# A change to a kernel

A Trainium2 kernel in Tile. Each change is traced through the code before it is run; then its result is given, and at the end why.

## The inputs

From the reference program:

~~~python
D_MODEL = 1024
BATCH = 1
SEQ = 1024
DEPTH = 1
HEAD_DIM = 64
N_Q_HEADS = 8
N_KV_HEADS = 2
WINDOW = 128
ATT_BLOCK = 128
N_BUCKETS = 32
MAX_DISTANCE = 128
REC_HEADS = 4
REC_KEY_DIM = 128
REC_VAL_DIM = 128
REC_CHUNK = 64
D_FF = 2816
PLE_DIM = 256
EPS = 1e-6
ATT_Q_W = N_Q_HEADS * HEAD_DIM
ATT_KV_W = N_KV_HEADS * HEAD_DIM
REC_K_W = REC_HEADS * REC_KEY_DIM
REC_V_W = REC_HEADS * REC_VAL_DIM
IN_W = ATT_Q_W + 2 * ATT_KV_W + 2 * REC_K_W + 2 * REC_V_W + 2 * D_MODEL
kernel_name = "hybrid_swa_hgrn2_macaron_block"
_drawn_inputs = setup_inputs
def setup_inputs(seed: int = 0) -> dict:
    key = jax.random.key(seed)
    ks = jax.random.split(key, 24)
    f32 = jnp.float32
    def nrm(k, shape, scale):
        return jax.random.normal(k, shape, f32) * scale
    def gain(k, shape):
        return 1.0 + 0.05 * jax.random.normal(k, shape, f32)
    return {
        "x": nrm(ks[0], (BATCH, SEQ, D_MODEL), 1.0),
        "p": nrm(ks[1], (DEPTH, BATCH, SEQ, PLE_DIM), 1.0),
        "rel_bias": nrm(ks[2], (N_BUCKETS, N_Q_HEADS), 0.5),
        "lb_param": nrm(ks[3], (DEPTH + 1, REC_K_W), 1.0),
        "norm_ffn1": gain(ks[4], (DEPTH, D_MODEL)),
        "w_ffn1_in": nrm(ks[5], (DEPTH, D_MODEL, 2 * D_FF), D_MODEL ** -0.5),
        "w_ffn1_out": nrm(ks[6], (DEPTH, D_FF, D_MODEL), D_FF ** -0.5),
        "norm_mix": gain(ks[7], (DEPTH, D_MODEL)),
        "w_in": nrm(ks[8], (DEPTH, D_MODEL, IN_W), D_MODEL ** -0.5),
        "attn_sinks": nrm(ks[9], (DEPTH, N_Q_HEADS), 1.0),
        "rec_norm": gain(ks[10], (DEPTH, REC_VAL_DIM)),
        "w_att_proj": nrm(ks[11], (DEPTH, ATT_Q_W, D_MODEL), ATT_Q_W ** -0.5),
        "w_rec_proj": nrm(ks[12], (DEPTH, REC_V_W, D_MODEL), REC_V_W ** -0.5),
        "w_out": nrm(ks[13], (DEPTH, D_MODEL, D_MODEL), D_MODEL ** -0.5),
        "norm_ffn2": gain(ks[14], (DEPTH, D_MODEL)),
        "w_ffn2_in": nrm(ks[15], (DEPTH, D_MODEL, 2 * D_FF), D_MODEL ** -0.5),
        "w_ffn2_out": nrm(ks[16], (DEPTH, D_FF, D_MODEL), D_FF ** -0.5),
        "norm_ple": gain(ks[17], (DEPTH, D_MODEL)),
        "w_ple_gate": nrm(ks[18], (DEPTH, D_MODEL, D_MODEL), D_MODEL ** -0.5),
        "w_ple_proj": nrm(ks[19], (DEPTH, PLE_DIM, D_MODEL), PLE_DIM ** -0.5),
        "norm_final": gain(ks[20], (D_MODEL,)),
    }
def setup_inputs(seed=0):
    import zlib
    import numpy as np
    out = dict(_drawn_inputs(seed))
    spreads = {}
    factors = {'norm_ffn1': 2.678,
     'attn_sinks': 8.0,
     'rec_norm': 3.9,
     'norm_ffn2': 3.284,
     'norm_ple': 54.312,
     'rel_bias': 3.733}
    for name, (base, spread) in spreads.items():
        noise = np.random.default_rng([zlib.crc32(name.encode()), seed]).standard_normal(out[name].shape)
        drawn = base * np.exp(spread * noise) if base else spread * noise
        out[name] = __import__('jax').numpy.asarray(drawn.astype(out[name].dtype))
    for name, factor in factors.items():
        out[name] = (out[name] * factor).astype(out[name].dtype)
    return out
~~~

## The kernel

This version passes the check below.

~~~python
from contextlib import ExitStack
import concourse.bass as bass
import concourse.tile as tile
from concourse import bass_utils, mybir
from concourse._compat import with_exitstack
F32 = mybir.dt.float32
F32R = mybir.dt.float32r
I32 = mybir.dt.int32
AF = mybir.ActivationFunctionType
ALU = mybir.AluOpType
AX = mybir.AxisListType
P = 128
T = 1024
HB = 512
D = 1024
DC = D // P
DFF = 2816
FC = DFF // P
PLE = 256
EPS = 1e-6
NEG = -1e30
ATT_SCALE = 64 ** -0.5
C_AQ, C_AK, C_AV, C_RQ, C_RF, C_RI, C_RG, C_GA, C_GB = 0, 512, 640, 768, 1280, 1792, 2304, 2816, 3840
NB = T // P
HALVES = (slice(0, HB), slice(HB, T))
R_FFN1, R_MIX, R_FFN2, R_PLE, R_FINAL, R_LB0, R_LB1, R_REC = 0, 8, 16, 24, 32, 40, 44, 48
N_ROWS = 49
@with_exitstack
def kernel_body(ctx: ExitStack, tc: tile.TileContext, x, p, rel_bias, lb_param, norm_ffn1, w_ffn1_in,
                      w_ffn1_out, norm_mix, w_in, attn_sinks, rec_norm, w_att_proj, w_rec_proj, w_out,
                      norm_ffn2, w_ffn2_in, w_ffn2_out, norm_ple, w_ple_gate, w_ple_proj, norm_final,
                      c_ident, c_onehot, c_negrow, c_levels, out):
    nc = tc.nc
    const = ctx.enter_context(tc.tile_pool(name="const", bufs=1))
    blk_pool = ctx.enter_context(tc.tile_pool(name="blk", bufs=38))
    stage = ctx.enter_context(tc.tile_pool(name="stage", bufs=3))
    scr_pool = ctx.enter_context(tc.tile_pool(name="scr", bufs=5))
    small = ctx.enter_context(tc.tile_pool(name="small", bufs=3))
    psum = ctx.enter_context(tc.tile_pool(name="psum", bufs=8, space=bass.MemoryType.PSUM))
    dram = ctx.enter_context(tc.tile_pool(name="dram", bufs=1, space=bass.MemoryType.DRAM))
    def blk(dt=F32, name="blk"):
        return blk_pool.tile([P, T], dt, name=name, tag="blk")
    def scr(name="scr"):
        return scr_pool.tile([P, HB], F32, name=name, tag="scr")
    def bank():
        return psum.tile([P, HB], F32, name="ps", tag="ps")
    def f32(t):
        return t.bitcast(F32)
    ident = const.tile([P, P], F32, name="ident")
    nc.sync.dma_start(ident, c_ident)
    levels = const.tile([P, 7 * 64], I32, name="levels")
    ones = const.tile([P, 1], F32, name="ones")
    nc.vector.memset(ones, 1.0)
    def split(src, dt_hi, dt_lo, hi_eng=None, lo_eng=None):
        (hi_eng or nc.scalar.copy)(dt_hi, src)
        (lo_eng or nc.vector).tensor_sub(dt_lo, src, f32(dt_hi))
    def load_w(src, kc):
        raw = stage.tile([P, kc * P], F32, name="wraw", tag="wraw")
        if callable(src):
            src(raw)
        else:
            nc.sync.dma_start(raw.rearrange("p (k c) -> p k c", c=P), src)
        hi = stage.tile([P, kc * P], F32R, name="whi", tag="whi")
        lo = stage.tile([P, kc * P], F32R, name="wlo", tag="wlo")
        split(raw, hi, lo)
        return hi, lo
    def passes(w, k, xhi, xlo):
        wh = w[0][:, k * P:(k + 1) * P]
        wl = w[1][:, k * P:(k + 1) * P]
        return (wh, xhi[k]), (wh, xlo[k]), (wl, xhi[k])
    side = []
    def side_step():
        if side:
            side[0][0] -= 1
            if side[0][0] == 0:
                side.pop(0)[1]()
    def gemm_steps(w, kc, xhi, xlo, ps):
        for k in range(kc):
            for n, (wk, xk) in enumerate(passes(w, k, xhi, xlo)):
                for b in range(2):
                    nc.tensor.matmul(ps[b], wk, xk[:, HALVES[b]], start=(k == 0 and n == 0),
                                     stop=(k == kc - 1 and n == 2))
            side_step()
            yield
    def gemm(src, kc, xhi, xlo):
        w = load_w(src, kc)
        ps = [bank(), bank()]
        for _ in gemm_steps(w, kc, xhi, xlo, ps):
            pass
        return ps
    def cols(w, c, n=P, k0=0, kc=DC):
        return w[k0 * P:(k0 + kc) * P, c:c + n].rearrange("(k p) c -> p k c", p=P)
    def stats(acc, n_feat, nt=NB):
        ps = bank()
        for t in range(nt):
            nc.tensor.matmul(ps[:, t:t + 1], acc[:, t * P:(t + 1) * P], ones, start=True, stop=True)
        v = small.tile([P, nt], F32, name="st_v", tag="st_v")
        nc.vector.tensor_scalar(v, ps[:, 0:nt], 1.0 / n_feat, EPS, ALU.mult, ALU.add)
        s = small.tile([P, nt], F32, name="st_s", tag="st_s")
        nc.scalar.activation(s, v, AF.Sqrt)
        r = small.tile([P, nt], F32, name="st_r", tag="st_r")
        nc.vector.reciprocal(r, s)
        for _ in range(1):
            r2 = small.tile([P, nt], F32, name="st_r2", tag="st_r2")
            nc.vector.tensor_mul(r2, r, r)
            nc.vector.tensor_mul(r2, r2, v)
            nc.vector.tensor_scalar(r2, r2, -0.5, 1.5, ALU.mult, ALU.add)
            rn = small.tile([P, nt], F32, name="st_r", tag="st_r")
            nc.vector.tensor_mul(rn, r, r2)
            r = rn
        return r
    def bcast(r, name):
        rb = blk(name=name)
        for b in range(2):
            ps = bank()
            for t in range(4):
                nc.tensor.transpose(ps[:, t * P:(t + 1) * P], r[:, 4 * b + t:4 * b + t + 1].to_broadcast([P, P]),
                                    ident)
            nc.scalar.copy(rb[:, HALVES[b]], ps)
        return rb
    R = {}
    def stats_later(acc, name):
        def first():
            R["r"] = stats(acc, D)
        def second():
            R["rstd"] = bcast(R["r"], "rstd")
        side.extend([[4, first], [3, second]])
    def add_square(acc, h, c):
        if c == 0:
            nc.scalar.activation(acc, h, AF.Square)
        else:
            for sl in HALVES:
                sq = scr("sq")
                nc.scalar.activation(sq, h[:, sl], AF.Square)
                nc.gpsimd.tensor_add(acc[:, sl], acc[:, sl], sq)
    def prep(h, gcol, name):
        hi = blk(F32R, name + "h")
        lo = blk(F32R, name + "l")
        for sl in HALVES:
            nc.scalar.activation(hi[:, sl], h[:, sl], AF.Copy, scale=gcol)
            nc.vector.scalar_tensor_tensor(lo[:, sl], h[:, sl], gcol, f32(hi)[:, sl], ALU.mult, ALU.subtract)
        return hi, lo
    rows = const.tile([64, P], F32, name="rows")
    nc.sync.dma_start(rows[R_FFN1:R_FFN1 + DC, :], norm_ffn1.rearrange("o (c q) -> (o c) q", q=P))
    xcol = []
    for c in range(DC):
        r = blk(name="xcol")
        for b in range(2):
            nc.sync.dma_start(r[:, HALVES[b]].rearrange("p (t q) -> p t q", q=P),
                              x[0, HALVES[b], c * P:(c + 1) * P].rearrange("(t p) q -> p t q", p=P))
        xcol.append(r)
    for r0, src in ((R_MIX, norm_mix), (R_FFN2, norm_ffn2), (R_PLE, norm_ple)):
        nc.scalar.dma_start(rows[r0:r0 + DC, :], src.rearrange("o (c q) -> (o c) q", q=P))
    nc.scalar.dma_start(rows[R_FINAL:R_FINAL + DC, :], norm_final.rearrange("(c q) -> c q", q=P))
    nc.scalar.dma_start(rows[R_LB0:R_LB0 + 8, :], lb_param.rearrange("l (c q) -> (l c) q", q=P))
    nc.scalar.dma_start(rows[R_REC:R_REC + 1, :], rec_norm)
    pcol = const.tile([P, N_ROWS], F32, name="pcol")
    def gain(r, c):
        return pcol[:, r + c:r + c + 1]
    ps = bank()
    nc.tensor.transpose(ps[:, 0:DC], rows[0:DC, :], ident[0:DC, 0:DC])
    nc.vector.tensor_copy(pcol[:, 0:DC], ps[:, 0:DC])
    hT = []
    acc = blk(name="acc")
    xg = []
    for c in range(DC):
        h = blk(name="hT")
        hi = blk(F32R, "xgh")
        lo = blk(F32R, "xgl")
        for b, sl in enumerate(HALVES):
            ps = bank()
            for t in range(4):
                nc.tensor.transpose(ps[:, t * P:(t + 1) * P], xcol[c][:, (4 * b + t) * P:(4 * b + t + 1) * P], ident)
            nc.scalar.activation(hi[:, sl], ps, AF.Copy, scale=gain(R_FFN1, c))
            nc.vector.scalar_tensor_tensor(lo[:, sl], ps, gain(R_FFN1, c), f32(hi)[:, sl], ALU.mult, ALU.subtract)
            (nc.vector.tensor_copy if b else nc.scalar.copy)(h[:, sl], ps)
        hT.append(h)
        xg.append((hi, lo))
    def first_stats():
        for c in range(DC):
            add_square(acc, hT[c], c)
    def first_acc():
        R["r"] = stats(acc, D)
    def first_rstd():
        R["rstd"] = bcast(R["r"], "rstd")
    side.extend([[6, first_stats], [9, first_acc], [1, first_rstd]])
    def small_params():
        ps = bank()
        nc.tensor.transpose(ps[:, 0:N_ROWS], rows[0:N_ROWS, :], ident[0:N_ROWS, 0:N_ROWS])
        nc.vector.tensor_copy(pcol[:, DC:], ps[:, DC:N_ROWS])
    sinks = const.tile([P, 8], F32, name="sinks")
    lb = const.tile([P, 4], F32, name="lb")
    lb1 = const.tile([P, 4], F32, name="lb1")
    reld = dram.tile([8, P * 384], F32, name="reld")
    def parameters():
        small_params()
        nc.scalar.dma_start(levels, c_levels)
        rel_t = const.tile([32, 8], F32, name="rel_t")
        nc.scalar.dma_start(rel_t, rel_bias)
        onehot = blk(name="onehot")
        nc.scalar.dma_start(onehot[0:32, 0:384], c_onehot)
        nc.scalar.dma_start(onehot[0:8, 384:768], c_negrow)
        nc.scalar.dma_start(sinks, attn_sinks.to_broadcast([P, 8]))
        ps = bank()
        nc.tensor.matmul(ps[0:8, 0:384], rel_t, onehot[0:32, 0:384], start=True, stop=True)
        relrow = small.tile([8, 384], F32, name="relrow", bufs=1)
        nc.vector.tensor_add(relrow, ps[0:8, 0:384], onehot[0:8, 384:768])
        nc.scalar.dma_start(reld.rearrange("h (r k) -> h r k", k=384),
                            relrow.rearrange("h (o k) -> h o k", o=1).to_broadcast([8, P, 384]))
        lbm = small.tile([P, 4], F32, name="lbm", bufs=1)
        nc.vector.tensor_max(lbm, pcol[:, R_LB0:R_LB0 + 4], pcol[:, R_LB1:R_LB1 + 4])
        lbe = small.tile([P, 2, 4], F32, name="lbe", bufs=1)
        for j, r in enumerate((R_LB0, R_LB1)):
            nc.vector.tensor_sub(lbe[:, j, :], pcol[:, r:r + 4], lbm)
        nc.scalar.activation(lbe, lbe, AF.Exp)
        lbs = small.tile([P, 4], F32, name="lbs", bufs=1)
        nc.vector.tensor_add(lbs, lbe[:, 0, :], lbe[:, 1, :])
        nc.vector.reciprocal(lbs, lbs)
        nc.vector.tensor_mul(lb, lbe[:, 0, :], lbs)
        nc.vector.tensor_scalar(lb1, lb, -1.0, 1.0, ALU.mult, ALU.add)
    side.append([20, parameters])
    GROUPS = (6, 6, 5, 5)
    def swiglu(hT, xg, w_up, w_down, next_row, after):
        xhi = [a for a, _ in xg]
        xlo = [a for _, a in xg]
        f0 = 0
        nxt = []
        acc = None
        for gi, gn in enumerate(GROUPS):
            ghi, glo = [], []
            for f in range(f0, f0 + gn):
                wg = load_w(cols(w_up, f * P), DC)
                wu = load_w(cols(w_up, DFF + f * P), DC)
                pg, pu = [bank(), bank()], [bank(), bank()]
                sg = gemm_steps(wg, DC, xhi, xlo, pg)
                su = gemm_steps(wu, DC, xhi, xlo, pu)
                if f == 0:
                    for _ in zip(sg, su):
                        pass
                for _ in sg:
                    pass
                for _ in su:
                    pass
                gh, gl = blk(F32R, "gh"), blk(F32R, "gl")
                for b, sl in enumerate(HALVES):
                    a = scr("a")
                    nc.vector.tensor_mul(a, pg[b], R["rstd"][:, sl])
                    nc.scalar.activation(a, a, AF.Silu)
                    u = scr("u")
                    nc.vector.tensor_mul(u, pu[b], R["rstd"][:, sl])
                    nc.gpsimd.tensor_mul(a, a, u)
                    nc.scalar.copy(gh[:, sl], a)
                    nc.vector.tensor_sub(gl[:, sl], a, f32(gh)[:, sl])
                ghi.append(gh)
                glo.append(gl)
            last = gi == len(GROUPS) - 1
            for c in range(DC):
                ps = gemm(cols(w_down, c * P, P, f0, gn), gn, ghi, glo)
                for b, sl in enumerate(HALVES):
                    nc.vector.scalar_tensor_tensor(hT[c][:, sl], ps[b], 0.5, hT[c][:, sl], ALU.mult, ALU.add)
                if last:
                    if acc is None:
                        acc = blk(name="acc")
                    nxt.append(prep(hT[c], gain(next_row, c), "xg"))
                    add_square(acc, hT[c], c)
                    after(c)
            f0 += gn
        return nxt, acc
    hspill = dram.tile([DC, P, T], F32, name="hspill")
    def spill(c):
        nc.sync.dma_start(hspill[c], hT[c])
    xg, acc = swiglu(hT, xg, w_ffn1_in[0], w_ffn1_out[0], R_MIX, spill)
    stats_later(acc, "mix")
    W = w_in[0]
    xhi = [a for a, _ in xg]
    xlo = [a for _, a in xg]
    tasks = {}
    queue = []
    def proj_task(src, name):
        w = load_w(src, DC)
        ps = [bank(), bank()]
        yield from gemm_steps(w, DC, xhi, xlo, ps)
        o = blk(name=name)
        for b, sl in enumerate(HALVES):
            nc.vector.tensor_mul(o[:, sl], ps[b], R["rstd"][:, sl])
        tasks[name] = o
    def gate_task(j, c):
        w = load_w(cols(W, (C_GA, C_GB)[j] + c * P), DC)
        ps = [bank(), bank()]
        yield from gemm_steps(w, DC, xhi, xlo, ps)
        for b, sl in enumerate(HALVES):
            o = scr("gl")
            nc.vector.tensor_mul(o, ps[b], R["rstd"][:, sl])
            nc.sync.dma_start(gspill[j, c, :, sl], o)
    def pump(n):
        while n and queue:
            try:
                next(queue[0])
                n -= 1
            except StopIteration:
                queue.pop(0)
    def need(name):
        while name not in tasks:
            pump(1)
        return tasks.pop(name)
    def to_tok(src, name):
        o = blk(name=name)
        for b in range(2):
            ps = bank()
            for t in range(4):
                c = 4 * b + t
                nc.tensor.transpose(ps[:, t * P:(t + 1) * P], src[:, c * P:(c + 1) * P], ident)
            nc.scalar.copy(o[:, HALVES[b]], ps)
        return o
    def load_aq(i):
        def load(raw):
            rv = raw.rearrange("p (k j c) -> p k j c", j=2, c=64)
            for j in range(2):
                nc.sync.dma_start(rv[:, :, j, :], cols(W, C_AQ + (4 * j + i) * 64, 64))
        return load
    gspill = dram.tile([2, DC, P, T], F32, name="gspill")
    gates = [gate_task(j, c) for c in range(DC) for j in range(2)]
    def head_tasks(hh):
        return [proj_task(cols(W, c0 + hh * P), f"{n}{hh}")
                for n, c0 in (("ri", C_RI), ("rf", C_RF), ("rq", C_RQ), ("rg", C_RG))]
    queue += [proj_task(cols(W, C_AV), "av"), proj_task(load_aq(0), "aq0"), proj_task(cols(W, C_AK), "ak")]
    queue += [proj_task(load_aq(i), f"aq{i}") for i in range(1, 4)]
    queue += head_tasks(0) + gates[:6]
    for hh in range(1, 4):
        queue += head_tasks(hh)
    queue += gates[6:]
    bias = [blk(name="bias") for _ in range(2)]
    for j in range(2):
        src = bass.AP(reld.tensor, reld.offset + j * 4 * P * 384 + 127, [[383, P], [P * 384, 4], [1, 256]])
        nc.scalar.dma_start(bias[j].rearrange("p (h k) -> p h k", k=256), src)
    avT = need("av")
    aq = {0: need("aq0")}
    av = to_tok(avT, "av")
    ak = need("ak")
    def attention(i, u, q, dst):
        n0 = 2 * u
        s = blk(name="s")
        sv = s.rearrange("p (j n k) -> p j n k", j=2, n=2)
        for j in range(2):
            ps = bank()
            rows_ = slice(64 * j, 64 * j + 64)
            for m in range(2):
                n = n0 + m
                k0 = max(n - 1, 0) * P
                k1 = (n + 1) * P
                off = m * 256 + 256 - (k1 - k0)
                nc.tensor.matmul(ps[:, off:(m + 1) * 256], q[rows_, n * P:(n + 1) * P], ak[rows_, k0:k1],
                                 start=True, stop=True)
            bj = bias[j][:, i * 256:(i + 1) * 256]
            pv = ps.rearrange("p (n k) -> p n k", n=2)
            if n0 == 0:
                nc.vector.memset(sv[:, j, 0, 0:P], NEG)
                nc.vector.scalar_tensor_tensor(sv[:, j, 0, P:], pv[:, 0, P:], ATT_SCALE, bj[:, P:],
                                               ALU.mult, ALU.add)
                nc.vector.scalar_tensor_tensor(sv[:, j, 1, :], pv[:, 1, :], ATT_SCALE, bj, ALU.mult, ALU.add)
            else:
                nc.vector.scalar_tensor_tensor(
                    sv[:, j], pv, ATT_SCALE, bj.rearrange("p (o k) -> p o k", o=1).to_broadcast([P, 2, 256]),
                    ALU.mult, ALU.add)
        sink = sinks[:, i:i + 5:4].rearrange("p (j o) -> p j o", o=1).to_broadcast([P, 2, 2])
        m4 = small.tile([P, 2, 2], F32, name="m4", tag="m4")
        nc.vector.tensor_reduce(m4, sv, AX.X, ALU.max)
        nc.vector.tensor_max(m4, m4, sink)
        d4 = small.tile([P, 2, 2], F32, name="d4", tag="d4")
        nc.vector.tensor_sub(d4, sink, m4)
        nm4 = small.tile([P, 2, 2], F32, name="nm4", tag="nm4")
        nc.vector.tensor_scalar_mul(nm4, m4, -1.0)
        den = small.tile([P, 2, 2], F32, name="den", tag="den")
        for j in range(2):
            for m in range(2):
                nc.scalar.activation(sv[:, j, m, :], sv[:, j, m, :], AF.Exp, bias=nm4[:, j, m:m + 1],
                                     accum_out=den[:, j, m:m + 1])
        nc.scalar.activation(d4, d4, AF.Exp)
        nc.vector.tensor_add(den, den, d4)
        nc.vector.reciprocal(den, den)
        nc.vector.tensor_tensor(
            out=s.rearrange("p (a k) -> p a k", k=256), in0=s.rearrange("p (a k) -> p a k", k=256),
            in1=den.rearrange("p j (n o) -> p (j n) o", o=1).to_broadcast([P, 4, 256]), op=ALU.mult)
        yield
        sts = []
        for j in range(2):
            pt = bank()
            for a in range(4):
                if n0 == 0 and a == 0:
                    continue
                nc.tensor.transpose(pt[:, a * P:(a + 1) * P], s[:, (4 * j + a) * P:(4 * j + a + 1) * P], ident)
            a0 = P if n0 == 0 else 0
            st = scr("pT")
            nc.scalar.copy(st[:, a0:], pt[:, a0:])
            sts.append(st)
        yield
        po = bank()
        for j in range(2):
            st = sts[j]
            for m in range(2):
                n = n0 + m
                ks = [kb for kb in range(2) if n - 1 + kb >= 0]
                for kb in ks:
                    nc.tensor.matmul(po[64 * j:64 * j + 64, m * P:(m + 1) * P],
                                     av[:, (n - 1 + kb) * P + 64 * j:(n - 1 + kb) * P + 64 * j + 64],
                                     st[:, (2 * m + kb) * P:(2 * m + kb + 1) * P],
                                     start=(kb == ks[0]), stop=(kb == 1))
        nc.scalar.copy(dst[:, n0 * P:(n0 + 2) * P], po[:, 0:2 * P])
    def split_blk(src, name):
        hi, lo = blk(F32R, name + "h"), blk(F32R, name + "l")
        for sl in HALVES:
            split(src[:, sl], hi[:, sl], lo[:, sl])
        return hi, lo
    atts = []
    units = []
    outs = []
    for step in range(16 + 2):
        if step < 16:
            i, u = divmod(step, 4)
            if u == 0:
                q = aq.pop(0) if i == 0 else need(f"aq{i}")
                o = blk(name="att")
                outs.append(o)
            units.append(attention(i, u, q, o))
            next(units[step])
            pump(2)
        if 1 <= step <= 16:
            next(units[step - 1])
            pump(2)
        if step >= 2:
            next(units[step - 2], None)
            pump(2)
            if step % 4 == 1:
                atts.append(split_blk(outs[(step - 2) // 4], "as"))
    def pairs(ap, b):
        v = ap.rearrange("p (n x b) -> p n x b", x=2, b=b)
        return v[:, :, 0, :], v[:, :, 1, :]
    def hgrn(hh):
        vT = need(f"ri{hh}")
        f = need(f"rf{hh}")
        q = need(f"rq{hh}")
        rg = need(f"rg{hh}")
        k = blk(name="rk")
        for sl in HALVES:
            nc.scalar.activation(f[:, sl], f[:, sl], AF.Sigmoid)
            nc.vector.tensor_scalar(f[:, sl], f[:, sl], lb1[:, hh:hh + 1], lb[:, hh:hh + 1], ALU.mult, ALU.add)
            nc.vector.tensor_scalar(k[:, sl], f[:, sl], -1.0, 1.0, ALU.mult, ALU.add)
        nc.scalar.activation(rg, rg, AF.Sigmoid)
        yield
        vtok = to_tok(vT, "ri")
        yield
        at = blk(name="at")
        for b in range(2):
            ps = bank()
            for t in range(4):
                cs = slice((4 * b + t) * P, (4 * b + t + 1) * P)
                nc.tensor.matmul(ps[:, t * P:(t + 1) * P], k[:, cs], q[:, cs], start=True, stop=True)
            nc.vector.tensor_tensor(
                out=at[:, HALVES[b]].rearrange("p (c t) -> p c t", t=P), in0=ps.rearrange("p (c t) -> p c t", t=P),
                in1=ident.rearrange("p (o t) -> p o t", o=1).to_broadcast([P, 4, P]), op=ALU.mult)
        yield
        nc.gpsimd.tensor_mul(q, q, f)
        yield
        qs, ks, fl = q, k, f
        for lv in range(7):
            b = 1 << lv
            nb = 64 // b
            ps = bank()
            qu = qs.rearrange("p (c n x b) -> p c n x b", c=NB, x=2, b=b)[:, :, :, 1, :]
            for c in range(NB):
                nc.tensor.matmul(ps[:, c * 64:(c + 1) * 64], ks[:, c * P:(c + 1) * P], qu[:, c],
                                 start=True, stop=True)
            nc.vector.copy_predicated(
                at.rearrange("p (c n x b) -> p c n x b", c=NB, x=2, b=b)[:, :, :, 1, :],
                levels[:, lv * 64:(lv + 1) * 64].rearrange("p (o n b) -> p o n b", o=1, b=b)
                .to_broadcast([P, NB, nb, b]),
                ps.rearrange("p (c n b) -> p c n b", c=NB, b=b))
            n = T // b // 2
            fv = fl[:, 0:2 * n].rearrange("p (n x) -> p n x", x=2)
            fL, fU = fv[:, :, 0:1], fv[:, :, 1:2]
            kl, _ = pairs(ks, b)
            _, qu2 = pairs(qs, b)
            nc.gpsimd.tensor_tensor(out=qu2, in0=qu2, in1=fL.to_broadcast([P, n, b]), op=ALU.mult)
            nc.vector.tensor_tensor(out=kl, in0=kl, in1=fU.to_broadcast([P, n, b]), op=ALU.mult)
            fn = scr("F")
            nc.vector.tensor_tensor(out=fn[:, 0:n].rearrange("p (n x) -> p n x", x=1), in0=fL, in1=fU, op=ALU.mult)
            fl = fn
            yield
        kt = to_tok(ks, "kst")
        yield
        S = blk(name="S")
        dps = [bank(), bank()]
        for c in range(NB - 1):
            cs = slice(c * P, (c + 1) * P)
            d = dps[c // 4][:, (c % 4) * P:(c % 4 + 1) * P]
            nc.tensor.matmul(d, kt[:, cs], vtok[:, cs], start=True, stop=True)
            nx = S[:, (c + 1) * P:(c + 2) * P]
            if c == 0:
                nc.vector.tensor_copy(nx, d)
            else:
                nc.vector.scalar_tensor_tensor(nx, S[:, cs], fl[:, c:c + 1], d, ALU.mult, ALU.add)
        yield
        yield
        o = blk(name="rec")
        for b in range(2):
            ps = bank()
            for t in range(4):
                c = 4 * b + t
                cs = slice(c * P, (c + 1) * P)
                nc.tensor.matmul(ps[:, t * P:(t + 1) * P], vtok[:, cs], at[:, cs], start=True, stop=(c == 0))
                if c:
                    nc.tensor.matmul(ps[:, t * P:(t + 1) * P], S[:, cs], qs[:, cs], start=False, stop=True)
            nc.scalar.copy(o[:, HALVES[b]], ps)
        sq = blk(name="rsq")
        nc.scalar.activation(sq, o, AF.Square)
        yield
        r = stats(sq, P)
        yield
        rr = bcast(r, "rrstd")
        nc.gpsimd.tensor_mul(rg, rg, rr)
        nc.vector.scalar_tensor_tensor(o, o, gain(R_REC, 0), rg, ALU.mult, ALU.mult)
        recs.append(o)
    recs = []
    for hh in range(4):
        for _ in hgrn(hh):
            pump(2)
    recs = [split_blk(a, "rs") for a in recs]
    while queue:
        pump(1)
    def load_att_proj(c):
        def load(raw):
            for j in range(2):
                nc.sync.dma_start(
                    raw[64 * j:64 * j + 64, :].rearrange("p (k c) -> p k c", c=P),
                    w_att_proj[0, 256 * j:256 * j + 256, c * P:(c + 1) * P].rearrange("(k p) c -> p k c", p=64))
        return load
    def load_gates(c):
        g = []
        for j in range(2):
            t = blk(name="gate")
            nc.sync.dma_start(t, gspill[j, c])
            nc.scalar.activation(t, t, AF.Sigmoid)
            g.append(t)
        return g
    ms = []
    gts = {0: load_gates(0)}
    for c in range(DC):
        if c + 1 < DC:
            gts[c + 1] = load_gates(c + 1)
        ga, gb = gts.pop(c)
        pa = gemm(load_att_proj(c), 4, [a for a, _ in atts], [a for _, a in atts])
        pb = gemm(cols(w_rec_proj[0], c * P, P, 0, 4), 4, [a for a, _ in recs], [a for _, a in recs])
        mh, ml = blk(F32R, "mh"), blk(F32R, "ml")
        for b, sl in enumerate(HALVES):
            nc.vector.tensor_mul(ga[:, sl], pa[b], ga[:, sl])
            nc.vector.tensor_mul(gb[:, sl], pb[b], gb[:, sl])
            nc.gpsimd.tensor_add(ga[:, sl], ga[:, sl], gb[:, sl])
            split(ga[:, sl], mh[:, sl], ml[:, sl])
        ms.append((mh, ml))
    acc = blk(name="acc")
    xg = []
    for c in range(DC):
        h = blk(name="hT")
        nc.sync.dma_start(h, hspill[c])
        ps = gemm(cols(w_out[0], c * P), DC, [a for a, _ in ms], [a for _, a in ms])
        for b, sl in enumerate(HALVES):
            nc.vector.tensor_add(h[:, sl], ps[b], h[:, sl])
        xg.append(prep(h, gain(R_FFN2, c), "xg"))
        add_square(acc, h, c)
        nc.sync.dma_start(hspill[c], h)
    stats_later(acc, "f2")
    hT = []
    for c in range(DC):
        h = blk(name="hT")
        nc.sync.dma_start(h, hspill[c])
        hT.append(h)
    xg, acc = swiglu(hT, xg, w_ffn2_in[0], w_ffn2_out[0], R_PLE, lambda c: None)
    stats_later(acc, "ple")
    prow = [blk(name="prow") for _ in range(2)]
    for c in range(2):
        nc.sync.dma_start(prow[c].rearrange("p (t q) -> p t q", q=P),
                          p[0, 0, :, c * P:(c + 1) * P].rearrange("(t p) q -> p t q", p=P))
    pt = []
    orow = {}
    def embed():
        for j in range(2):
            ph, pl = blk(F32R, "ph"), blk(F32R, "pl")
            for b, sl in enumerate(HALVES):
                ps = bank()
                for t in range(4):
                    nc.tensor.transpose(ps[:, t * P:(t + 1) * P],
                                        prow[j][:, (4 * b + t) * P:(4 * b + t + 1) * P], ident)
                split(ps, ph[:, sl], pl[:, sl])
            pt.append((ph, pl))
    def product(src, kc, xs, sl):
        w = load_w(src, kc)
        ps = bank()[:, 0:sl.stop - sl.start]
        for k in range(kc):
            for n, (wk, xk) in enumerate(passes(w, k, [a for a, _ in xs], [a for _, a in xs])):
                nc.tensor.matmul(ps, wk, xk[:, sl], start=(k == 0 and n == 0), stop=(k == kc - 1 and n == 2))
            side_step()
        return ps
    def turn(c, t0, n, hg):
        ps = bank()
        for t in range(n):
            nc.tensor.transpose(ps[:, t * P:(t + 1) * P], hg[:, t * P:(t + 1) * P], ident)
            (nc.scalar.copy if t % 2 else nc.vector.tensor_copy)(
                orow[t0 + t][:, c * P:(c + 1) * P], ps[:, t * P:(t + 1) * P])
    def final(t0, n, acc):
        r = stats(acc, D, n)
        for t in range(n):
            o = orow.pop(t0 + t)
            if t % 2:
                nc.scalar.activation(o, o, AF.Copy, scale=r[:, t:t + 1])
            else:
                nc.vector.tensor_scalar_mul(o, o, r[:, t:t + 1])
            nc.sync.dma_start(out[0, (t0 + t) * P:(t0 + t + 1) * P, :], o)
    turns, finals = [], []
    for g0, gn in ((0, 4), (4, 2), (6, 2)):
        sl = slice(g0 * P, (g0 + gn) * P)
        width = gn * P
        acc = scr_pool.tile([P, HB], F32, name="facc", tag="facc", bufs=2)[:, 0:width]
        for c in range(DC):
            pg = product(cols(w_ple_gate[0], c * P), DC, xg, sl)
            if not pt:
                embed()
            if turns:
                turn(*turns.pop(0))
            if c == 1 and finals:
                final(*finals.pop(0))
            if c == 0:
                for t in range(gn):
                    orow[g0 + t] = blk(name="orow")
            pp = product(cols(w_ple_proj[0], c * P, P, 0, 2), 2, pt, sl)
            h = hT[c][:, sl]
            g = scr("g")[:, 0:width]
            nc.vector.tensor_mul(g, pg, R["rstd"][:, sl])
            nc.scalar.activation(g, g, AF.Sigmoid)
            nc.vector.tensor_mul(g, pp, g)
            nc.vector.tensor_add(h, h, g)
            hg = scr("hg")[:, 0:width]
            nc.gpsimd.tensor_scalar_mul(hg, h, gain(R_FINAL, c))
            if c == 0:
                nc.scalar.activation(acc, h, AF.Square)
            else:
                sq = scr("sq")[:, 0:width]
                nc.scalar.activation(sq, h, AF.Square)
                nc.vector.tensor_add(acc, acc, sq)
            turns.append((c, g0, gn, hg))
        finals.append((g0, gn, acc))
    turn(*turns.pop(0))
    final(*finals.pop(0))
_INS = ['x', 'p', 'rel_bias', 'lb_param', 'norm_ffn1', 'w_ffn1_in', 'w_ffn1_out', 'norm_mix', 'w_in',
        'attn_sinks', 'rec_norm', 'w_att_proj', 'w_rec_proj', 'w_out', 'norm_ffn2', 'w_ffn2_in', 'w_ffn2_out',
        'norm_ple', 'w_ple_gate', 'w_ple_proj', 'norm_final']
def _constants():
    import numpy as np
    ident = np.eye(P, dtype=np.float32)
    dist = 255 - np.arange(384)
    n = np.maximum(dist, 0)
    large = 16 + (np.log(np.maximum(n, 1) / 16) / np.log(128 / 16) * 16).astype(np.int32)
    bucket = np.where(n < 16, n, np.minimum(large, 31))
    valid = (dist >= 0) & (dist < 128)
    onehot = ((np.arange(32)[:, None] == bucket[None, :]) & valid[None, :]).astype(np.float32)
    negrow = np.broadcast_to(np.where(valid, 0.0, NEG).astype(np.float32), (8, 384))
    lev = np.zeros((P, 7, 64), np.int32)
    s = np.arange(P)
    for lv in range(7):
        b = 1 << lv
        u = np.arange(P).reshape(-1, 2, b)[:, 1, :].reshape(-1)
        lev[:, lv, :] = ((s[:, None] // (2 * b)) == (u[None, :] // (2 * b))) & ((s[:, None] // b) % 2 == 0)
    return [("ident", ident), ("onehot", onehot), ("negrow", negrow), ("levels", lev.reshape(P, 7 * 64))]
def kernel(**inputs):
    import numpy as _np
    import concourse.bacc as _bacc
    import concourse.tile as _tile
    from concourse import mybir as _mybir
    from concourse.bass_utils import run_bass_kernel_spmd as _run
    nc = _bacc.Bacc("TRN2", target_bir_lowering=False, num_devices=1)
    arrays, args = {}, []
    for name, a in [(n, inputs[n]) for n in _INS] + _constants():
        a = _np.ascontiguousarray(a)
        arrays[f"in_{name}_dram"] = a
        args.append(nc.dram_tensor(f"in_{name}_dram", a.shape, _mybir.dt.from_np(a.dtype),
                                   kind="ExternalInput").ap())
    args.append(nc.dram_tensor("out_0_dram", (1, T, D), F32, kind="ExternalOutput").ap())
    with _tile.TileContext(nc) as tc:
        kernel_body(tc, *args)
    r = _run(nc, [arrays], core_ids=[0])
    return r.results[0]["out_0_dram"]
~~~

## The check

Each version is built for the chip and then run in the instruction-level simulator with its race detector on. The run must end, and the outputs must be finite and agree with the reference within bounds. A version can fail by a data race, a semaphore race, a deadlock, NaN or inf, wrong values, a read of memory that it has not written, or a refusal by the build. The simulator fills memory that was never written with NaN and refuses most reads of bytes that still belong to an earlier tile. Tile gives a tile its slot at its first write; tiles of one tag take their slots in the order in which the code first writes them, while other ready work may be reordered; a deadlock over slots is found when the kernel is built. The race detector takes semaphore waits and drains, with what follows from them, as order. Queue order serves between TensorE's matmuls and transposes, except in the row-tile case below; on another engine it does not order a compute instruction's write after an earlier compute instruction's read, whatever the distance. It also counts as data races, when nothing orders them, two engines on one PSUM bank and 32-partition quadrant, reads included; two matmuls from different row tiles of one tiling mode into one bank and quadrant; and two Pool instructions in which different Q7 cores both read or both write the same 16 partitions, the cores being counted from each operand's start partition. A wait on an engine's compute instruction covers its earlier compute instructions. Most reads of SBUF or PSUM bytes last written under another tensor's name are refused, padding included.

## Change 1, to the kernel above

~~~diff
--- before.py
+++ after.py
@@ -49,17 +49,22 @@
     ident = const.tile([P, P], F32, name="ident")
     nc.sync.dma_start(ident, c_ident)
     levels = const.tile([P, 7 * 64], I32, name="levels")
-    ones = const.tile([P, 1], F32, name="ones")
-    nc.vector.memset(ones, 1.0)
+    warm = const.tile([P, 1], F32, name="warm")
+    nc.vector.memset(warm, 0.0)
+    nc.scalar.activation(warm, warm, AF.Silu)
     def split(src, dt_hi, dt_lo, hi_eng=None, lo_eng=None):
         (hi_eng or nc.scalar.copy)(dt_hi, src)
         (lo_eng or nc.vector).tensor_sub(dt_lo, src, f32(dt_hi))
-    def load_w(src, kc):
+    def load_raw(src, kc):
         raw = stage.tile([P, kc * P], F32, name="wraw", tag="wraw")
         if callable(src):
             src(raw)
         else:
             nc.sync.dma_start(raw.rearrange("p (k c) -> p k c", c=P), src)
+        return raw
+    def load_w(src, kc):
+        return split_w(load_raw(src, kc), kc)
+    def split_w(raw, kc):
         hi = stage.tile([P, kc * P], F32R, name="whi", tag="whi")
         lo = stage.tile([P, kc * P], F32R, name="wlo", tag="wlo")
         split(raw, hi, lo)
@@ -91,11 +96,15 @@
     def cols(w, c, n=P, k0=0, kc=DC):
         return w[k0 * P:(k0 + kc) * P, c:c + n].rearrange("(k p) c -> p k c", p=P)
     def stats(acc, n_feat, nt=NB):
-        ps = bank()
-        for t in range(nt):
-            nc.tensor.matmul(ps[:, t:t + 1], acc[:, t * P:(t + 1) * P], ones, start=True, stop=True)
         v = small.tile([P, nt], F32, name="st_v", tag="st_v")
-        nc.vector.tensor_scalar(v, ps[:, 0:nt], 1.0 / n_feat, EPS, ALU.mult, ALU.add)
+        for t0 in range(0, nt, 4):
+            n = min(4, nt - t0)
+            ps = bank()
+            for t in range(n):
+                nc.tensor.transpose(ps[:, t * P:(t + 1) * P], acc[:, (t0 + t) * P:(t0 + t + 1) * P], ident)
+            nc.vector.tensor_reduce(v[:, t0:t0 + n], ps[:, 0:n * P].rearrange("p (t q) -> p t q", q=P), AX.X,
+                                    ALU.add)
+        nc.vector.tensor_scalar(v, v, 1.0 / n_feat, EPS, ALU.mult, ALU.add)
         s = small.tile([P, nt], F32, name="st_s", tag="st_s")
         nc.scalar.activation(s, v, AF.Sqrt)
         r = small.tile([P, nt], F32, name="st_r", tag="st_r")
@@ -124,6 +133,7 @@
             R["r"] = stats(acc, D)
         def second():
             R["rstd"] = bcast(R["r"], "rstd")
+        R.pop("rstd", None)
         side.extend([[4, first], [3, second]])
     def add_square(acc, h, c):
         if c == 0:
@@ -142,18 +152,31 @@
         return hi, lo
     rows = const.tile([64, P], F32, name="rows")
     nc.sync.dma_start(rows[R_FFN1:R_FFN1 + DC, :], norm_ffn1.rearrange("o (c q) -> (o c) q", q=P))
-    xcol = []
-    for c in range(DC):
+    def load_x(c):
         r = blk(name="xcol")
         for b in range(2):
             nc.sync.dma_start(r[:, HALVES[b]].rearrange("p (t q) -> p t q", q=P),
                               x[0, HALVES[b], c * P:(c + 1) * P].rearrange("(t p) q -> p t q", p=P))
-        xcol.append(r)
+        return r
+    W1 = w_ffn1_in[0]
+    xcol, raws = [], []
+    for c in range(DC):
+        xcol.append(load_x(c))
+        if c in (1, 3):
+            raws.append(load_raw(cols(W1, DFF * len(raws)), DC))
     for r0, src in ((R_MIX, norm_mix), (R_FFN2, norm_ffn2), (R_PLE, norm_ple)):
-        nc.scalar.dma_start(rows[r0:r0 + DC, :], src.rearrange("o (c q) -> (o c) q", q=P))
-    nc.scalar.dma_start(rows[R_FINAL:R_FINAL + DC, :], norm_final.rearrange("(c q) -> c q", q=P))
-    nc.scalar.dma_start(rows[R_LB0:R_LB0 + 8, :], lb_param.rearrange("l (c q) -> (l c) q", q=P))
-    nc.scalar.dma_start(rows[R_REC:R_REC + 1, :], rec_norm)
+        nc.sync.dma_start(rows[r0:r0 + DC, :], src.rearrange("o (c q) -> (o c) q", q=P))
+    nc.sync.dma_start(rows[R_FINAL:R_FINAL + DC, :], norm_final.rearrange("(c q) -> c q", q=P))
+    nc.sync.dma_start(rows[R_LB0:R_LB0 + 8, :], lb_param.rearrange("l (c q) -> (l c) q", q=P))
+    nc.sync.dma_start(rows[R_REC:R_REC + 1, :], rec_norm)
+    nc.sync.dma_start(levels, c_levels)
+    rel_t = const.tile([32, 8], F32, name="rel_t")
+    nc.sync.dma_start(rel_t, rel_bias)
+    onehot = blk(name="onehot")
+    nc.sync.dma_start(onehot[0:32, 0:384], c_onehot)
+    nc.sync.dma_start(onehot[0:8, 384:768], c_negrow)
+    sinks = const.tile([P, 8], F32, name="sinks")
+    nc.sync.dma_start(sinks, attn_sinks.to_broadcast([P, 8]))
     pcol = const.tile([P, N_ROWS], F32, name="pcol")
     def gain(r, c):
         return pcol[:, r + c:r + c + 1]
@@ -163,6 +186,7 @@
     hT = []
     acc = blk(name="acc")
     xg = []
+    firsts = []
     for c in range(DC):
         h = blk(name="hT")
         hi = blk(F32R, "xgh")
@@ -176,36 +200,36 @@
             (nc.vector.tensor_copy if b else nc.scalar.copy)(h[:, sl], ps)
         hT.append(h)
         xg.append((hi, lo))
+        if c in (1, 3):
+            firsts.append(split_w(raws.pop(0), DC))
     def first_stats():
         for c in range(DC):
-            add_square(acc, hT[c], c)
+            for b, sl in enumerate(HALVES):
+                if c == 0:
+                    nc.scalar.activation(acc[:, sl], hT[c][:, sl], AF.Square)
+                else:
+                    sq = scr("sq")
+                    nc.scalar.activation(sq, hT[c][:, sl], AF.Square)
+                    (nc.vector if b else nc.gpsimd).tensor_add(acc[:, sl], acc[:, sl], sq)
     def first_acc():
         R["r"] = stats(acc, D)
     def first_rstd():
         R["rstd"] = bcast(R["r"], "rstd")
-    side.extend([[6, first_stats], [9, first_acc], [1, first_rstd]])
+    side.extend([[4, first_stats], [16, first_acc], [3, first_rstd]])
     def small_params():
         ps = bank()
         nc.tensor.transpose(ps[:, 0:N_ROWS], rows[0:N_ROWS, :], ident[0:N_ROWS, 0:N_ROWS])
         nc.vector.tensor_copy(pcol[:, DC:], ps[:, DC:N_ROWS])
-    sinks = const.tile([P, 8], F32, name="sinks")
     lb = const.tile([P, 4], F32, name="lb")
     lb1 = const.tile([P, 4], F32, name="lb1")
     reld = dram.tile([8, P * 384], F32, name="reld")
     def parameters():
         small_params()
-        nc.scalar.dma_start(levels, c_levels)
-        rel_t = const.tile([32, 8], F32, name="rel_t")
-        nc.scalar.dma_start(rel_t, rel_bias)
-        onehot = blk(name="onehot")
-        nc.scalar.dma_start(onehot[0:32, 0:384], c_onehot)
-        nc.scalar.dma_start(onehot[0:8, 384:768], c_negrow)
-        nc.scalar.dma_start(sinks, attn_sinks.to_broadcast([P, 8]))
         ps = bank()
         nc.tensor.matmul(ps[0:8, 0:384], rel_t, onehot[0:32, 0:384], start=True, stop=True)
         relrow = small.tile([8, 384], F32, name="relrow", bufs=1)
         nc.vector.tensor_add(relrow, ps[0:8, 0:384], onehot[0:8, 384:768])
-        nc.scalar.dma_start(reld.rearrange("h (r k) -> h r k", k=384),
+        nc.sync.dma_start(reld.rearrange("h (r k) -> h r k", k=384),
                             relrow.rearrange("h (o k) -> h o k", o=1).to_broadcast([8, P, 384]))
         lbm = small.tile([P, 4], F32, name="lbm", bufs=1)
         nc.vector.tensor_max(lbm, pcol[:, R_LB0:R_LB0 + 4], pcol[:, R_LB1:R_LB1 + 4])
@@ -218,8 +242,23 @@
         nc.vector.reciprocal(lbs, lbs)
         nc.vector.tensor_mul(lb, lbe[:, 0, :], lbs)
         nc.vector.tensor_scalar(lb1, lb, -1.0, 1.0, ALU.mult, ALU.add)
-    side.append([20, parameters])
+    side.append([30, parameters])
     GROUPS = (6, 6, 5, 5)
+    def activate(waiting, ghi, glo):
+        while waiting:
+            pg, pu = waiting.pop(0)
+            gh, gl = blk(F32R, "gh"), blk(F32R, "gl")
+            for b, sl in enumerate(HALVES):
+                a = scr("a")
+                nc.vector.tensor_mul(a, pg[b], R["rstd"][:, sl])
+                nc.scalar.activation(a, a, AF.Silu)
+                u = scr("u")
+                nc.vector.tensor_mul(u, pu[b], R["rstd"][:, sl])
+                nc.gpsimd.tensor_mul(a, a, u)
+                nc.scalar.copy(gh[:, sl], a)
+                nc.vector.tensor_sub(gl[:, sl], a, f32(gh)[:, sl])
+            ghi.append(gh)
+            glo.append(gl)
     def swiglu(hT, xg, w_up, w_down, next_row, after):
         xhi = [a for a, _ in xg]
         xlo = [a for _, a in xg]
@@ -227,32 +266,25 @@
         nxt = []
         acc = None
         for gi, gn in enumerate(GROUPS):
-            ghi, glo = [], []
+            ghi, glo, waiting = [], [], []
             for f in range(f0, f0 + gn):
-                wg = load_w(cols(w_up, f * P), DC)
-                wu = load_w(cols(w_up, DFF + f * P), DC)
-                pg, pu = [bank(), bank()], [bank(), bank()]
+                start = len(firsts) > 0
+                if start:
+                    wg, wu = firsts.pop(0), firsts.pop(0)
+                else:
+                    wg = load_w(cols(w_up, f * P), DC)
+                    wu = load_w(cols(w_up, DFF + f * P), DC)
+                pg = [bank(), bank()]
                 sg = gemm_steps(wg, DC, xhi, xlo, pg)
-                su = gemm_steps(wu, DC, xhi, xlo, pu)
-                if f == 0:
-                    for _ in zip(sg, su):
+                if not start:
+                    for _ in sg:
                         pass
-                for _ in sg:
-                    pass
-                for _ in su:
-                    pass
-                gh, gl = blk(F32R, "gh"), blk(F32R, "gl")
-                for b, sl in enumerate(HALVES):
-                    a = scr("a")
-                    nc.vector.tensor_mul(a, pg[b], R["rstd"][:, sl])
-                    nc.scalar.activation(a, a, AF.Silu)
-                    u = scr("u")
-                    nc.vector.tensor_mul(u, pu[b], R["rstd"][:, sl])
-                    nc.gpsimd.tensor_mul(a, a, u)
-                    nc.scalar.copy(gh[:, sl], a)
-                    nc.vector.tensor_sub(gl[:, sl], a, f32(gh)[:, sl])
-                ghi.append(gh)
-                glo.append(gl)
+                pu = [bank(), bank()]
+                for _ in gemm_steps(wu, DC, xhi, xlo, pu):
+                    next(sg, None)
+                waiting.append((pg, pu))
+                if "rstd" in R:
+                    activate(waiting, ghi, glo)
             last = gi == len(GROUPS) - 1
             for c in range(DC):
                 ps = gemm(cols(w_down, c * P, P, f0, gn), gn, ghi, glo)
@@ -332,7 +364,7 @@
     bias = [blk(name="bias") for _ in range(2)]
     for j in range(2):
         src = bass.AP(reld.tensor, reld.offset + j * 4 * P * 384 + 127, [[383, P], [P * 384, 4], [1, 256]])
-        nc.scalar.dma_start(bias[j].rearrange("p (h k) -> p h k", k=256), src)
+        nc.sync.dma_start(bias[j].rearrange("p (h k) -> p h k", k=256), src)
     avT = need("av")
     aq = {0: need("aq0")}
     av = to_tok(avT, "av")
@@ -592,8 +624,7 @@
                                         prow[j][:, (4 * b + t) * P:(4 * b + t + 1) * P], ident)
                 split(ps, ph[:, sl], pl[:, sl])
             pt.append((ph, pl))
-    def product(src, kc, xs, sl):
-        w = load_w(src, kc)
+    def product(w, kc, xs, sl):
         ps = bank()[:, 0:sl.stop - sl.start]
         for k in range(kc):
             for n, (wk, xk) in enumerate(passes(w, k, [a for a, _ in xs], [a for _, a in xs])):
@@ -610,46 +641,60 @@
         r = stats(acc, D, n)
         for t in range(n):
             o = orow.pop(t0 + t)
-            if t % 2:
-                nc.scalar.activation(o, o, AF.Copy, scale=r[:, t:t + 1])
-            else:
-                nc.vector.tensor_scalar_mul(o, o, r[:, t:t + 1])
-            nc.sync.dma_start(out[0, (t0 + t) * P:(t0 + t + 1) * P, :], o)
+            nc.scalar.activation(o[:, HALVES[0]], o[:, HALVES[0]], AF.Copy, scale=r[:, t:t + 1])
+            nc.vector.tensor_scalar_mul(o[:, HALVES[1]], o[:, HALVES[1]], r[:, t:t + 1])
+            for sl in HALVES:
+                nc.sync.dma_start(out[0, (t0 + t) * P:(t0 + t + 1) * P, sl], o[:, sl])
     turns, finals = [], []
-    for g0, gn in ((0, 4), (4, 2), (6, 2)):
-        sl = slice(g0 * P, (g0 + gn) * P)
-        width = gn * P
-        acc = scr_pool.tile([P, HB], F32, name="facc", tag="facc", bufs=2)[:, 0:width]
-        for c in range(DC):
-            pg = product(cols(w_ple_gate[0], c * P), DC, xg, sl)
-            if not pt:
-                embed()
-            if turns:
-                turn(*turns.pop(0))
-            if c == 1 and finals:
-                final(*finals.pop(0))
-            if c == 0:
-                for t in range(gn):
-                    orow[g0 + t] = blk(name="orow")
-            pp = product(cols(w_ple_proj[0], c * P, P, 0, 2), 2, pt, sl)
-            h = hT[c][:, sl]
-            g = scr("g")[:, 0:width]
-            nc.vector.tensor_mul(g, pg, R["rstd"][:, sl])
-            nc.scalar.activation(g, g, AF.Sigmoid)
-            nc.vector.tensor_mul(g, pp, g)
-            nc.vector.tensor_add(h, h, g)
-            hg = scr("hg")[:, 0:width]
+    def gate_chunk(c, t0, n, acc, wg, wp):
+        sl = slice(t0 * P, (t0 + n) * P)
+        width = n * P
+        pg = product(wg, DC, xg, sl)
+        if not pt:
+            embed()
+        while turns:
+            turn(*turns.pop(0))
+        pp = product(wp, 2, pt, sl)
+        while finals and finals[0][3] <= 0:
+            final(*finals.pop(0)[:3])
+        for f in finals:
+            f[3] -= 1
+        h = hT[c][:, sl]
+        g = scr("g")[:, 0:width]
+        nc.vector.tensor_mul(g, pg, R["rstd"][:, sl])
+        nc.scalar.activation(g, g, AF.Sigmoid)
+        nc.vector.tensor_mul(g, pp, g)
+        nc.vector.tensor_add(h, h, g)
+        hg = scr("hg")[:, 0:width]
+        if c == DC - 1:
+            nc.vector.tensor_scalar_mul(hg, h, gain(R_FINAL, c))
+        else:
             nc.gpsimd.tensor_scalar_mul(hg, h, gain(R_FINAL, c))
-            if c == 0:
-                nc.scalar.activation(acc, h, AF.Square)
-            else:
-                sq = scr("sq")[:, 0:width]
-                nc.scalar.activation(sq, h, AF.Square)
-                nc.vector.tensor_add(acc, acc, sq)
-            turns.append((c, g0, gn, hg))
-        finals.append((g0, gn, acc))
-    turn(*turns.pop(0))
-    final(*finals.pop(0))
+        if c == 0:
+            for t in range(n):
+                orow[t0 + t] = blk(name="orow")
+            nc.scalar.activation(acc, h, AF.Square)
+        else:
+            sq = scr("sq")[:, 0:width]
+            nc.scalar.activation(sq, h, AF.Square)
+            nc.vector.tensor_add(acc, acc, sq)
+        turns.append((c, t0, n, hg))
+        if c == DC - 1:
+            finals.append([t0, n, acc, 0])
+    for parts in ([(0, 4, 0)], [(4, 2, 0), (6, 2, 1)]):
+        fa = scr_pool.tile([P, HB], F32, name="facc", tag="facc", bufs=2)
+        accs = [fa[:, (t0 % 4) * P:(t0 % 4 + n) * P] for t0, n, _ in parts]
+        ws = {}
+        for c in range(DC + parts[-1][2]):
+            if c < DC:
+                ws[c] = (load_w(cols(w_ple_gate[0], c * P), DC), load_w(cols(w_ple_proj[0], c * P, P, 0, 2), 2))
+            for (t0, n, lag), acc in zip(parts, accs):
+                if 0 <= c - lag < DC:
+                    gate_chunk(c - lag, t0, n, acc, *ws[c - lag])
+    while turns:
+        turn(*turns.pop(0))
+    for f in finals:
+        final(*f[:3])
 _INS = ['x', 'p', 'rel_bias', 'lb_param', 'norm_ffn1', 'w_ffn1_in', 'w_ffn1_out', 'norm_mix', 'w_in',
         'attn_sinks', 'rec_norm', 'w_att_proj', 'w_rec_proj', 'w_out', 'norm_ffn2', 'w_ffn2_in', 'w_ffn2_out',
         'norm_ple', 'w_ple_gate', 'w_ple_proj', 'norm_final']
~~~

### Trace

1. Hunks in order.
 a. `ones` goes; `warm` [P,1] is memset and put through Silu. `load_w` is divided into `load_raw` (tag `wraw`) and `split_w` (tags `whi`, `wlo`). The pool line `stage ... bufs=3` lies outside every hunk.
 b. `stats` becomes transposes into up to two `ps` banks plus `tensor_reduce` into `v`.
 c. `stats_later` pops `R["rstd"]`.
 d. `load_x`, with early raw loads of two FFN1 weights; the parameter DMAs move to sync; `onehot` (tag `blk`), `rel_t` and `sinks` move up.
 e. `firsts` is filled at c = 1 and 3; `first_stats` runs by halves; side counters become 4, 16, 3, 30.
 f. `activate` and `waiting` in `swiglu`; `pu` banks are taken after `pg`.
 g. The bias and `reld` DMAs move to sync.
 h. `product` takes ready weights; the tail becomes `gate_chunk` with `parts`, `lag` and `ws`; `final` scales by halves.

2. `warm`: `nc.vector.memset(warm, 0.0)` writes all of it before the Silu reads it, and nothing reads it later. `ones` had one reader, the old `stats`. This closes.

3. `stats` arithmetic. The transpose of `acc[:, (t0 + t) * P:...]` puts tokens on partitions and 128 features along the free axis. The view `p (t q)` reduced over X gives `v[token, t]`, the same column sum the matmul with ones gave. For nt = 8, t0 is 0 then 4, with n = 4, and `v` columns 0..3 and 4..7 are all written before `tensor_scalar(v, v, ...)`. For nt = 2, one bank is used and columns 0..255 are written and read. VectorE takes one PSUM input, which the Trainium skill's PSUM page allows. This closes.

4. Early weights. `raws[0]` loads column 0 and `raws[1]` column 2816, the first `wg` and `wu`. At c = 1 and c = 3 each is split, so `firsts` holds two (hi, lo) pairs, two of three `whi` slots. At f = 0 both are popped. The f = 1 `wg` takes slot 3, and its `wu` takes a slot that f = 0 releases after its matmuls, which need nothing from f = 1. This closes.

5. Side counters and PSUM at the start. For f = 0 each trip advances `su` once and `sg` once, so 16 side steps pass: `first_stats` at 4. `first_acc` comes at 20 and `first_rstd` at 23, both inside the 8 `sg` steps (17..24) of f = 1. Does PSUM run out? The f = 0 banks held for `rstd` are 4, f = 1 `pg` is 2, so 6 are held. `stats` uses the remaining 2, freed by the reduces; `bcast` uses 2, freed by the copies; then `pu` of f = 1 takes 2. Total 8 of 8, with each wait met by work already issuable. `"rstd" in R` is then true and both waiting pairs are activated. `parameters` at 53 falls in f = 3's `sg` with 2 banks held there. This closes.

6. `blk` slots. Group 0 at its fullest: xg 16, hT 8, rstd 1, gh/gl 12, which is 37 of 38. `onehot` lives until step 53 (f = 3), when only six gh/gl tiles exist. This closes.

7. `R.pop("rstd", None)`. After "mix", `second` fires at step 7, inside the first `proj_task`'s 8 steps, before its read of `R["rstd"]`. After "f2", it fires in f = 0's `sg`. After "ple", it fires within the first gate `product` (8 side steps). Every read comes after the rebind. This closes.

8. Moved DMAs. `rel_t`, `onehot`, `sinks` and `levels` are written under the same names before their readers; the rows needed by `small_params` are DMAed well before it. On sync these are ordinary HWDGE copies. Tile tracks the tile accesses. This closes.

9. Tail, first part: `[(0, 4, 0)]`, trips c = 0..7. Each trip loads `ws[c]`, one gate pair and one proj pair, two `whi` tiles, and `gate_chunk(c, ...)` reads both in the same trip. Previous tiles have no reader left. Three slots suffice.

10. Tail, second part: `[(4, 2, 0), (6, 2, 1)]`, `range(9)`. Trip c = 0: `ws[0]` writes gate0 (slot A) and proj0 (slot B). Only the first entry runs; the second has c - lag = -1. Gate0 and proj0 still have readers at trip 1: `gate_chunk(c - lag, ..., *ws[c - lag])` with c - lag = 0.
 Trip c = 1 loads before any chunk: gate1 takes slot C. Proj1 has the same tag, `tag="whi"`, as `product`'s proj weights come through the same `load_w`; it needs a fourth slot. The same holds for `wlo`.

11. Question: can a slot come free before proj1 is needed? Slot A is released after the last reader of gate0, `product(wg, ...)` of chunk (0, t0=6). Slot B is released after `product(wp, ...)` of that chunk. Slot C is released after chunk (1, t0=6), in trip 2. In code order chunk (1, t0=4) precedes chunk (0, t0=6), and its `pp = product(wp, 2, pt, sl)` reads proj1.

12. Question: may the scheduler run chunk (0, t0=6)'s gate matmuls ahead? They write a fresh tile from `bank()`, tag `ps`. Tiles of one tag are first written in code order, and the `pp` bank of chunk (1, t0=4) comes earlier. That bank's first write is the matmul whose stationary operand is proj1's `whi`. So the later bank cannot be written first. Cycle: proj1's split waits for slot A or B; that waits for chunk (0, t0=6)'s products; their bank follows the `pp` bank of chunk (1, t0=4); that waits for proj1. More free PSUM banks do not help, since the order binds. Even releasing A alone would need that same blocked product.

13. Remaining places. `facc` has 2 buffers and two tiles are made. Pending `hg` count: each `gate_chunk` drains `turns` before writing `g`, so at most one old `hg` is held with 5 `scr` slots. `final` rows are released by DMA. In `final`, ScalarE and VectorE work on disjoint column halves of `o`. No other fault appears.

14. Weighing. The only fault found is the four live `whi` tiles against `bufs=3` at trip c = 1 of the second tail part. It is independent of timing and is met while slots are assigned at build. The forecast is a deadlock found by the build.

Verdict before the run: it deadlocks (chance of passing: 4 in 100).

### Result

The version deadlocked.

~~~text
DeadlockException: Deadlock detected!
Tile whi_15101 (needed by I-15103, InstTensorCopy from kernel.py::56) is waiting for a slot of tag 'whi' (without tag= or offset=, a tile's tag is its name) of pool 'stage' (bufs=3); all of that tag's slots are held by whi_14998, whi_15004, whi_15095.
Tile wraw_15305 (needed by I-15306, InstDMACopy from kernel.py::63) is waiting for a slot of tag 'wraw' (without tag= or offset=, a tile's tag is its name) of pool 'stage' (bufs=3); all of that tag's slots are held by wraw_15099, wraw_15199, wraw_15205.
If the tiles on a line above must be live at the same time, raise bufs= for their tag or give some of them another tag.
  line 732, in kernel: with _tile.TileContext(nc) as tc:
~~~

## Trying a fix

Steps 10 to 12 found this: `whi_15101` is the proj weight of trip 1, and `whi_14998`, `whi_15004` and `whi_15095` are gate0, proj0 and gate1, filling `bufs=3`. The `wraw` line is likely its consequence, raw tiles waiting behind blocked splits.

~~~diff
--- before.py
+++ after.py
@@ -688,8 +688,9 @@
         for c in range(DC + parts[-1][2]):
             if c < DC:
-                ws[c] = (load_w(cols(w_ple_gate[0], c * P), DC), load_w(cols(w_ple_proj[0], c * P, P, 0, 2), 2))
+                ws[c] = load_w(cols(w_ple_gate[0], c * P), DC)
             for (t0, n, lag), acc in zip(parts, accs):
                 if 0 <= c - lag < DC:
-                    gate_chunk(c - lag, t0, n, acc, *ws[c - lag])
+                    wp = load_w(cols(w_ple_proj[0], (c - lag) * P, P, 0, 2), 2)
+                    gate_chunk(c - lag, t0, n, acc, ws[c - lag], wp)
     while turns:
         turn(*turns.pop(0))
~~~

Each chunk now loads its own small proj weight, so only two gates and one proj are live, three of three slots, and every slot wait points at readers earlier in the code. The lag and the gate sharing stay. No SBUF is added, which matters because raising `bufs=3` would add 8 KiB to a nearly full memory. Eight more small loads come in. The remaining risk is a race or wrong value elsewhere that the build failure hid. Chance of passing: 87 in 100.

The patched version passed the check.

The run confirms that the `whi` cycle was the only fault the check finds. The patched version was not run on a chip. The patch cures the fault, keeping the lag and the shared gate weights. It gives up sharing the proj split between the two ranges and loading it before the range loop. Separate tags for proj's `hi` and `lo` could keep both, but two proj tiles of 1 KiB per partition must be live under each, 4 KiB in all, so room would have to be found for them; that version was not built. For "would add 8 KiB": raising `stage`'s `bufs=3` adds 12 KiB per partition over three tags; 8 KiB covers `whi` and `wlo` alone.

## Why change 1 failed

The deciding rule is in the check's text: tiles of one tag are first written in code order. It binds the `ps` banks, so the products that would free gate0 or proj0 cannot start ahead of the `pp` bank that waits for proj1. Before the change, `product` loaded its weights just before use, and the products of one token range came before those of the next.

On a chip. The build stops while the instructions are being ordered, so no program exists and nothing reaches a chip.

The trace in hindsight. The forecast before the first run was right, and steps 10 to 12 decided it. The second waiting tag, `wraw`, was not foreseen. Step 5's side counts recount as 4, 20, 23 and 53, and step 6's total as 37 of 38. The pass of the patched version bears out, for the simulator, steps 2 to 8, since the lines they trace stand unchanged in it.

To carry over. When a lagged loop makes one trip's weights serve the next trip, count the tiles of each tag live at the second trip's load, before the lagged reader runs, against `bufs`. Then check whether the read that would free a slot must write a tile ordered after one that needs the missing slot.
